# A change to a kernel

A Trainium2 kernel in raw Bass. Each change is traced through the code before it is run; then its result is given, and at the end why.

## The inputs

From the reference program:

~~~python
D_MODEL = 2048
BATCH = 1
SEQ = 256
DEPTH = 1
DEC_BATCH = 1
DEC_SEQ = 256
PAST_LEN = 128
RET_HEADS = 8
RET_DK = 128
RET_DV = 128
RET_QK = RET_HEADS * RET_DK
RET_WIDTH = RET_HEADS * RET_DV
CHUNK = 128
DIFF_HEADS = 8
DIFF_DQK = 64
DIFF_DV = 128
DIFF_QK = DIFF_HEADS * 2 * DIFF_DQK
DIFF_WIDTH = DIFF_HEADS * DIFF_DV
Q_BLOCK = 128
MIX_WIDTH = RET_WIDTH + DIFF_WIDTH
P_IN = 2 * RET_QK + 2 * RET_WIDTH + 2 * DIFF_QK + DIFF_WIDTH
PEER_HEADS = 8
PEER_NKEYS = 128
PEER_N = PEER_NKEYS * PEER_NKEYS
PEER_QDIM = 256
PEER_TOPK = 16
TOKEN_BLOCK = 128
EPS = 1e-6
kernel_name = "hybrid_retention_diffattn_peer_encoder"
_drawn_inputs = setup_inputs
def setup_inputs(seed: int = 0) -> dict:
    key = jax.random.key(seed)
    ks = jax.random.split(key, 32)
    f32 = jnp.float32
    nrm = lambda k, shape, s: jax.random.normal(k, shape, f32) * s
    base_logit = jnp.log(2.0 ** (5.0 + jnp.arange(RET_HEADS, dtype=f32)) - 1.0)
    return {
        "x_prompt": nrm(ks[0], (BATCH, SEQ, D_MODEL), 1.0),
        "x_sample": nrm(ks[1], (DEC_BATCH, DEC_SEQ, D_MODEL), 1.0),
        "c_prompt": nrm(ks[2], (BATCH, D_MODEL), 1.0),
        "c_sample": nrm(ks[3], (DEC_BATCH, D_MODEL), 1.0),
        "ada_w": nrm(ks[4], (DEPTH, D_MODEL, 6 * D_MODEL), 0.5 * D_MODEL ** -0.5),
        "ada_b": nrm(ks[5], (DEPTH, 6 * D_MODEL), 0.02),
        "mix_pre_w": 1.0 + nrm(ks[6], (DEPTH, D_MODEL), 0.02),
        "mix_post_w": 1.0 + nrm(ks[7], (DEPTH, D_MODEL), 0.02),
        "ffn_pre_w": 1.0 + nrm(ks[8], (DEPTH, D_MODEL), 0.02),
        "ffn_post_w": 1.0 + nrm(ks[9], (DEPTH, D_MODEL), 0.02),
        "w_in": nrm(ks[10], (DEPTH, D_MODEL, P_IN), D_MODEL ** -0.5),
        "w_out": nrm(ks[11], (DEPTH, MIX_WIDTH, D_MODEL), MIX_WIDTH ** -0.5),
        "ret_decay_fwd": base_logit[None] + nrm(ks[12], (DEPTH, RET_HEADS), 0.1),
        "ret_decay_bwd": base_logit[None] + nrm(ks[13], (DEPTH, RET_HEADS), 0.1),
        "ret_gn_w": 1.0 + nrm(ks[14], (DEPTH, RET_WIDTH), 0.02),
        "diff_lambda_q1": nrm(ks[15], (DEPTH, DIFF_DQK), 0.1),
        "diff_lambda_k1": nrm(ks[16], (DEPTH, DIFF_DQK), 0.1),
        "diff_lambda_q2": nrm(ks[17], (DEPTH, DIFF_DQK), 0.1),
        "diff_lambda_k2": nrm(ks[18], (DEPTH, DIFF_DQK), 0.1),
        "diff_subln_w": 1.0 + nrm(ks[19], (DEPTH, DIFF_DV), 0.02),
        "peer_w_query": nrm(ks[20], (DEPTH, D_MODEL, PEER_HEADS * PEER_QDIM), D_MODEL ** -0.5),
        "peer_sub_keys": nrm(ks[21], (DEPTH, PEER_HEADS, 2, PEER_NKEYS, PEER_QDIM // 2), (PEER_QDIM // 2) ** -0.5),
        "peer_u": nrm(ks[22], (DEPTH, PEER_N, D_MODEL), D_MODEL ** -0.5),
        "peer_v": nrm(ks[23], (DEPTH, PEER_N, D_MODEL), D_MODEL ** -0.5),
    }
def setup_inputs(seed=0):
    import zlib
    import numpy as np
    out = dict(_drawn_inputs(seed))
    spreads = {}
    factors = {'ffn_post_w': 8.0, 'ret_gn_w': 2.908}
    for name, (base, spread) in spreads.items():
        noise = np.random.default_rng([zlib.crc32(name.encode()), seed]).standard_normal(out[name].shape)
        drawn = base * np.exp(spread * noise) if base else spread * noise
        out[name] = __import__('jax').numpy.asarray(drawn.astype(out[name].dtype))
    for name, factor in factors.items():
        out[name] = (out[name] * factor).astype(out[name].dtype)
    return out
~~~

## The kernel

This version passes the check below. Parts that the changes do not touch are left out, as marked.

~~~python
import math
import numpy as np
P = 128
D = 2048
KD = D // P
SEQ = 256
GROUPS = 2
TPG = SEQ // P
NT = GROUPS * TPG
T = NT * P
HEADS = 8
DQK = 64
MODS = 6
# ... lines 14 to 21 left out
NKEYS = 128
TOPK = 16
# ... lines 24 to 27 left out
GATHERED = 1
DT = NT - GATHERED
ND = DT * P
RING = 4
HALF = D // 2
PAIRS = NKEYS // 2
def build_program(nc, x, ct, c_rows, ada_w, ada_wt, ada_b, rows, w_t, w_v, w_o, w_q, keys_t, decay, lams, post1, pre2, post2,
                  u_t, u_tab, v_tab, ident_c, dist_c, alibi_c, iota_c, out, mod_d, silu_d, g_d, w_d):
# ... lines 36 to 40 left out
    ds = bass.ds
    with ExitStack() as ctx:
        def sbuf(name, shape, dtype=f32):
            return ctx.enter_context(nc.sbuf_tensor("sb_" + name, shape, dtype))
# ... lines 45 to 50 left out
        big_x, big_h, big_m, big_w = (arena[:, a:a + n] for a, n in zip((X0, H0, M0, W0), sizes))
        small = sbuf("small", [P, 11264])
        def placed(name, at, shape, dtype=f32):
            return nc.alloc_sbuf_tensor_at("sb_" + name, shape, dtype, offset=base + 4 * at)
        def rounded(name, at, shape):
            return placed(name, at, shape, f32r)
# ... lines 57 to 63 left out
        slab_t = big_w[:, 0:8192].rearrange("p (k c) -> p k c", k=KD)
        slab_v = big_w[:, 8192:14336].rearrange("p (k c) -> p k c", k=KD)
        def carver(arena):
            at = [0]
            def take(n):
                at[0] += n
                assert at[0] <= arena.shape[1], at[0]
                return arena[:, at[0] - n:at[0]]
            return take
        take = carver(small)
# ... lines 74 to 80 left out
        ret_p = take(GROUPS * 512).rearrange("p (g s t) -> p g s t", g=GROUPS, s=TPG)
# ... lines 82 to 85 left out
        take = carver(small)
        keys_sb = take(2 * PEER_HEADS * NKEYS)
# ... lines 88 to 92 left out
        eidx = small[:, 8192:8704].bitcast(u32).rearrange("p (t s) -> p t s", t=NT)
        gates = small[:, 8704:9216].rearrange("p (t s) -> p t s", t=NT)
        mod_rows = small[0:GROUPS, 0:2 * NB].rearrange("g (r n) -> g r n", r=2)
        cols_in = small[:, 6 * NB + 256:6 * NB + 384]
        lam_in = small[:, 6 * NB:6 * NB + 4 * DQK].rearrange("p (v d) -> p v d", v=4)
        bias_rows = small[0:GROUPS, 3 * NB:5 * NB].rearrange("g (r n) -> g r n", r=2)
        ada_ring = [big_w[:, 0:8192], big_h]
        silu_r, silu_re = (small[0:GROUPS * KD, a:a + P] for a in (4096, 4096 + P))
        silu_b = big_x[:, 0:GROUPS * D].rearrange("p (g d) -> p g d", g=GROUPS)
# ... lines 102 to 115 stand in the diff
        at += 2 * D
        g_ring = arena[:, at:at + 2 * ND].rearrange("p (r n) -> p r n", r=2)
        gelu_sb = arena[:, at + 2 * ND:at + 4 * ND].rearrange("p (r n) -> p r n", r=2)
        w_ring = arena[:, at + 4 * ND:at + 6 * ND].rearrange("p (r n) -> p r n", r=2)
        at += 6 * ND
        raw_hi = rounded("raw_hi", at, [P, 2, D])
        raw_lo = rounded("raw_lo", at + 2 * D, [P, 2, D])
        at = W0 + D
        h2_hi = rounded("h2_hi", at, [P, KD, ND])
        h2_lo = rounded("h2_lo", at + KD * ND, [P, KD, ND])
# ... lines 126 to 128 left out
        y_dense = arena[:, at + 12 * ND:at + 12 * ND + DT * D].rearrange("p (t d) -> p t d", t=DT)
        acc = big_h[:, 0:D]
        gate2_sb, post2_sb, out_sb, out2_sb = (small[:, i * D:(i + 1) * D] for i in range(4))
# ... lines 132 to 137 left out
        lg_all = take(2 * HEADS)
        lg_t = [take(2 * HEADS) for _ in range(3)]
# ... lines 140 to 146 left out
        coef = take(4 * 2).rearrange("p (u m) -> p u m", u=4)
        iota = sbuf("iota", [P, NKEYS])
        iota16 = iota[:, 0:TOPK]
        stage = [take(RING).bitcast(u32) for _ in range(2)]
        hid = take(RING)
# ... lines 152 to 155 left out
        mod_cols = hid_all.rearrange("p (g c) -> p g c", g=GROUPS)
        mod_part = take(4 * 8).rearrange("p (s g c) -> p s g c", s=2, g=GROUPS)
# ... lines 158 to 171 left out
        pick = take(2 * NT * TOPK).rearrange("p (m t k) -> p m t k", m=2, t=NT)
        soft_e = take(NT * TOPK)
        pair_id = take(NT * TOPK).rearrange("p (t k) -> p t k", t=NT)
        psum = ctx.enter_context(nc.psum_tensor("ps_all", [P, 8 * NB], f32))
        def bank(i):
            return psum[:, i * NB:(i + 1) * NB]
        names = """consts rows_in x_in cols_in sumsq silu_e silu colsT cols_ev a1_cols lg_e lam_e lg_rdy
            silu_rows silu_out silu_in col_in0 col_in1 col_in2 col_in3 col_a col_used late_cols late_t late_row late_out bias_in
# ... lines 180 to 188 stand in the diff
        S = {n: semaphore("s_" + n) for n in names}
        block = ctx.enter_context(nc.Block())
        def wait(eng, name, value):
            if not isinstance(value, int) or value > 0:
                eng.wait_ge(S[name], value)
        def wait_alone(eng, name, value):
            wait(eng, name, value)
            eng.sem_inc(S["spare"], 1)
        PRE1, GN, SUB = 4 * KD, 5 * KD, 5 * KD + HEADS
# ... lines 198 to 201 left out
        def _(sp):
# ... lines 203 to 205 left out
            sp.dma_start(iota[:, :], iota_c).then_inc(S["consts"], 16)
            sp.dma_start(lg_all, decay.partition_broadcast(P)).then_inc(S["rows_in"], 16)
            sp.dma_start(lam_in, lams.partition_broadcast(P)).then_inc(S["rows_in"], 16)
            sp.dma_start(cols_in[MOD_ROWS:MOD_ROWS + KD + HEADS + 1, :], rows).then_inc(S["cols_in"], 16)
            def ada_load(n, r):
                sp.dma_start(ada_ring[r], ada_w[ds(n, 1)].rearrange("a p k n -> p (a k) n")).then_inc(S[f"ada_in{r}"], 16)
                sp.dma_start(bias_rows[:, r, :], ada_b[:, ds(n * NB, NB)].partition_broadcast(GROUPS)).then_inc(S[f"ada_in{r}"], 16)
            def mod_store(n, r):
                sp.wait_ge(S["ada_row"], n + 1)
                sp.dma_start(mod_d[:, ds(n * NB, NB)], mod_rows[:, r, :]).then_inc(S[f"mod_out{r}"], 16)
# ... lines 216 to 221 left out
            with sp.Fori(0, ADA_BLOCKS // 2 - 1) as i:
# ... lines 223 to 230 left out
            for g in range(GROUPS):
                sp.dma_start(cols_in[g * 2 * KD:(g + 1) * 2 * KD, :],
                             mod_d[g, 0:2 * D].rearrange("(r c) -> r c", c=P)).then_inc(S["cols_in"], 16)
            def slab_loads(h):
                wait(sp, "proj", 8 * (h - 1) + 4)
                sp.dma_start(slab_t, w_t[ds(h, 1)].rearrange("a p k n -> p (a k) n")).then_inc(S["w_t_in"], 16)
# ... lines 237 to 239 left out
                sp.dma_start(alibi, alibi_c[ds(h - 1, 1)].rearrange("a p t k -> p (a t) k")).then_inc(S["alibi_in"], 16)
                wait(sp, "proj", 8 * (h - 1) + 8)
                sp.dma_start(slab_v, w_v[ds(h, 1)].rearrange("a p k n -> p (a k) n")).then_inc(S["w_v_in"], 16)
# ... lines 243 to 246 left out
            sp.dma_start(dist, dist_c).then_inc(S["rows_in"], 16)
            slab_loads(1)
            with sp.Fori(2, HEADS) as h:
                slab_loads(h)
            sp.wait_ge(S["dif_sd"], 4 * (HEADS - 1))
            sp.dma_start(alibi, alibi_c[HEADS - 1]).then_inc(S["alibi_in"], 16)
            def wo_load(n, r):
                sp.dma_start(wo_ring[r], w_o[ds(n, 1)].rearrange("a p k n -> p (a k) n")).then_inc(S[f"wo_in{r}"], 16)
# ... lines 255 to 263 stand in the diff
                    .then_inc(S["bias_in"], 16)
            for t in range(NT):
                sp.dma_start(x_sb[:, t, :], x[t * P:(t + 1) * P, :]).then_inc(S["x_in"], 16)
            sp.wait_ge(S["late_row"], 1)
            for g in range(GROUPS):
# ... lines 269 to 287 stand in the diff
                    sp.wait_ge(S["q_mm"], 2 * (i * 2 + r - 1))
                    sp.dma_start(wq_ring[r], w_q[ds(i * 2 + r, 1)].rearrange("a p k n -> p (a k) n")).then_inc(S[f"wq_in{r}"], 16)
            for t in range(DT):
                sp.wait_ge(S["g_ev"], 32 * (t + 1) + 4)
                sp.dma_start(g_d[:, :, t * P:(t + 1) * P].rearrange("i j n -> j i n"), table_sb).then_inc(S["g_out"], 16)
            sp.wait_ge(S["g_out"], 16 * DT + 1)
            def u_load(n, r):
                wait(sp, "raw_lo", n - 1)
                sp.dma_start(raw_ring[:, r, :], u_t[ds(n, 1)].rearrange("a p d -> p (a d)")).then_inc(S[f"ru_in{r}"], 16)
            def g_load(n, r):
                wait(sp, "w_rdy", n + 1)
                sp.dma_start(g_ring[:, r, :], g_d[ds(n, 1)].rearrange("a p n -> p (a n)")).then_inc(S[f"rg_in{r}"], 16)
            def up_store(n, r):
                sp.wait_ge(S["w_rdy"], n + 3)
                sp.dma_start(w_d[ds(n, 1)].rearrange("a p n -> p (a n)"), w_ring[:, r, :]).then_inc(S[f"w_out{r}"], 16)
# ... lines 303 to 307 left out
            with sp.Fori(1, NKEYS // 2 - 1) as i:
# ... lines 309 to 312 left out
            for r in range(2):
                g_load(NKEYS - 2 + r, r)
                up_store(NKEYS - 4 + r, r)
            for r in range(2):
                up_store(NKEYS - 2 + r, r)
            for r in range(2):
                sp.wait_ge(S[f"w_out{r}"], 16 * NKEYS // 2)
            def down_loads(half, m, r, n):
                wait(sp, "raw_lo", NKEYS + n - 1)
                v = v_tab[ds(m * 2 * P, 2 * P), ds(half * HALF, HALF)].rearrange("(e p) d -> p e d", e=2)
                sp.dma_start(raw_ring[:, r, :].rearrange("p (e d) -> p e d", e=2), v).then_inc(S[f"rv_in{r}"], 16)
                wait(sp, "wlo", n - 1)
                sp.dma_start(wraw_ring[:, r, :, :], w_d[ds(2 * m, 2)].rearrange("e p n -> p e n")).then_inc(S[f"rw_in{r}"], 16)
            sp.wait_ge(S["up_mm"], NKEYS)
            for r in range(2):
                down_loads(0, r, r, r)
            with sp.Fori(1, PAIRS // 2) as i:
                for r in range(2):
                    down_loads(0, 2 * i + r, r, 2 * i + r)
            with sp.Fori(0, PAIRS // 2) as i:
                for r in range(2):
                    down_loads(1, 2 * i + r, r, PAIRS + 2 * i + r)
            sp.wait_ge(S["gr_used"], 2 * SLOTS + RING)
            sp.dma_start(post2_sb, post2.partition_broadcast(P)).then_inc(S["fin_in"], 16)
            for t in range(NT):
                g = t // TPG
                if t % TPG == 0:
                    wait(sp, "y", t)
                    sp.dma_start(gate2_sb, mod_d[g:g + 1, 5 * D:6 * D].partition_broadcast(P)).then_inc(S["fin_in"], 16)
# ... lines 342 to 345 left out
        def _(pe):
            mm = nc.tensor.matmul
            def ada_block(i, r):
# ... lines 349 to 351 left out
                for k in range(KD):
                    last = mm(bank(r)[0:GROUPS, :], silu_c[:, k * GROUPS:(k + 1) * GROUPS], ada_ring[r][:, k, :],
# ... lines 354 to 358 left out
            with pe.Fori(1, ADA_BLOCKS // 2) as i:
# ... lines 360 to 363 left out
            n_rows = MOD_ROWS + KD + HEADS + 1
# ... lines 365 to 373 left out
            def project(h, n):
# ... lines 375 to 382 left out
                for k in range(KD):
                    if n < 4:
                        last = mm(bank(n), slab_t[:, k, n * P:(n + 1) * P], h_t[:, k, :], start=k == 0, stop=k == KD - 1)
# ... lines 386 to 389 left out
            def ret_scores(a, g):
                wait(pe, "proj_ev", 8 * a + 2)
                wait(pe, "out_te", 2 * (a - 1) + g + 1)
# ... lines 393 to 476 left out
            with pe.Fori(2, HEADS) as h:
                head_step(h, h - 1)
            head_step(None, HEADS - 1)
            def wo_block(i, r):
                wait(pe, f"wo_in{r}", 16 * (i + 1))
                wait(pe, "wo_dve" if r else "wo_act", NT * i)
                for t in range(NT):
                    for k in range(KD):
                        last = mm(bank(4 * r + t)[:, 0:WOC], mix_t[:, k, t * P:(t + 1) * P], wo_ring[r][:, k, :],
                                  start=k == 0, stop=k == KD - 1)
                    last.then_inc(S["wo_mm"], 1)
            pe.wait_ge(S["out_te"], 2 * HEADS)
# ... lines 489 to 493 left out
            with pe.Fori(1, D // WOC // 2) as i:
                for r in range(2):
                    wo_block(i, r)
            pe.wait_ge(S["wo_act"], NT * D // WOC // 2)
            for t in range(NT):
                pe.wait_ge(S["h2"], t + 1)
                for kk in range(4):
                    wait(pe, "h2tr_ev", 4 * (t - 1) + kk + 1)
# ... lines 502 to 504 left out
                    last.then_inc(S["h2tr"], 1)
            def route_head(i, r):
                hd = i * 2 + r
                wait(pe, f"wq_in{r}", 16 * (i + 1))
                for m in range(2):
                    wait(pe, "q_ev", 2 * (hd - 1) + m + 1)
                    for k in range(KD):
                        last = mm(bank(m), wq_ring[r][:, k, m * P:(m + 1) * P], h2_t[:, k, :], start=k == 0, stop=k == KD - 1)
                    last.then_inc(S["q_mm"], 1)
                for m in range(2):
                    wait(pe, "q_ev", 2 * hd + m + 1)
                    wait(pe, "sc_dve", 2 * (hd - 2) + m + 1)
                    for t in range(NT):
                        last = mm(bank(2 + m + 4 * r)[:, t * P:(t + 1) * P], qt_sb[:, m, t * P:(t + 1) * P],
                                  keys_sb[:, ds((2 * hd + m) * NKEYS, NKEYS)], start=True, stop=True)
                    last.then_inc(S["sc_mm"], 1)
            pe.wait_ge(S["h2tr_ev"], 4 * NT)
# ... lines 522 to 524 left out
            with pe.Fori(1, PEER_HEADS // 2) as i:
                for r in range(2):
                    route_head(i, r)
            pe.wait_ge(S["g_fin"], 1)
            for v, src in enumerate((slot_keys[:, 0], slot_keys[:, 1], gates)):
                for t in range(DT):
                    last = nc.tensor.transpose(bank(4 + v)[:, t * P:(t + 1) * P], src[:, GATHERED + t, :], ident[:, :])
            last.then_inc(S["bs_t"], 1)
            pe.wait_ge(S["bs_ev"], 1)
            with pe.Fori(0, DT * P // 16) as i:
                for s in range(4):
                    n = i * 4 + s
# ... lines 537 to 543 stand in the diff
                (a_hi, a_lo), (b_hi, b_lo) = parts
                mm(b, a_hi, b_hi, start=start, stop=False)
                mm(b, a_hi, b_lo, start=False, stop=False)
                return mm(b, a_lo, b_hi, start=False, stop=stop)
            pe.wait_ge(S["h2_lo"], 1)
            with pe.Fori(0, NKEYS // 2) as i:
                for r in range(2):
                    n = 2 * i + r
                    wait(pe, "raw_lo", n + 1)
                    wait(pe, "gelu", n + 1)
                    for k in range(KD):
                        e = slice(k * P, (k + 1) * P)
                        last = split_products(bank(4 + r)[:, 0:ND], ((raw_hi[:, r, e], raw_lo[:, r, e]), (h2_hi[:, k, :], h2_lo[:, k, :])),
                                              k == 0, k == KD - 1)
                    last.then_inc(S["up_mm"], 1)
            def down_pair(n, r, first, final):
                wait(pe, "raw_lo", NKEYS + n + 1)
                wait(pe, "wlo", n + 1)
                for e in range(2):
                    start, stop = first and e == 0, final and e == 1
                    for t in range(DT):
                        toks = slice(t * P, (t + 1) * P)
                        hi, lo = w_hi[:, r, e, toks], w_lo[:, r, e, toks]
                        for w, vs in ((hi, raw_hi), (hi, raw_lo), (lo, raw_hi)):
                            for b in range(2):
                                cols_ = slice(e * HALF + b * NB, e * HALF + (b + 1) * NB)
                                last = mm(bank(2 * t + b), w, vs[:, r, cols_], start=start and w is hi and vs is raw_hi,
                                          stop=stop and w is lo)
                last.then_inc(S["down_mm"], 1)
            for half in range(2):
                if half:
                    pe.wait_ge(S["down_ev"], 2 * DT)
                for r in range(2):
                    down_pair(half * PAIRS + r, r, r == 0, False)
                with pe.Fori(1, PAIRS // 2 - 1) as i:
# ... lines 579 to 583 left out
        def _(act):
# ... lines 585 to 599 left out
            for k in range(0, KD, 2):
                act.wait_ge(S["xtr"], k + 1)
                for g in range(GROUPS):
# ... lines 603 to 610 left out
            def evacuate(h, n):
                wait(act, "proj", 8 * h + n + 1)
                if n < 4:
                    wait(act, "ret_s" if n < 2 else "dif_s", 2 * h if n < 2 else 4 * h)
                    dst = (k_t, q_t, dk_t, dq_t)[n]
                    acti(dst, bank(n), ACT.Copy, scale=P ** -0.5 if n == 0 else 1.0).then_inc(S["proj_ev"], 1)
# ... lines 617 to 640 left out
            def out_evacuate(a, w):
                wait_alone(act, "out_t", 2 * a + w + 1)
                scale = sub_w if w else cols[:, ds(GN + a, 1)]
                acti(mix_t[:, ds(a + w * HEADS, 1), :].rearrange("p a t -> p (a t)"), bank(4 + w), ACT.Copy, scale=scale)\
                    .then_inc(S["out_te"], 1)
# ... lines 646 to 671 left out
            with act.Fori(2, HEADS) as h:
                head_step(h, h - 1)
            head_step(None, HEADS - 1)
            def wo_evacuate(i):
                for t in range(NT):
                    wait_alone(act, "wo_mm", (2 * i) * NT + t + 1)
                    acti(o_sb[:, t, ds(2 * i * WOC, WOC)], bank(t)[:, 0:WOC], ACT.Copy).then_inc(S["wo_act"], 1)
            with act.Fori(0, D // WOC // 2) as i:
                wo_evacuate(i)
            act.wait_ge(S["wo_dve"], NT * D // WOC // 2)
            act.wait_ge(S["wo_act"], NT * D // WOC // 2)
            junk = psum[:, 4 * NB:8 * NB]
            for t in range(NT):
                wait(act, "o_sq", t)
                acti(junk, o_sb[:, t, :], ACT.Square, accum_out=ss_x[:, t:t + 1]).then_inc(S["o_sq"], 1)
            def h2_evacuate(t):
                for kk in range(4):
                    act.wait_ge(S["h2tr"], 4 * t + kk + 1)
                    acti(h2_t[:, 4 * kk:4 * kk + 4, t * P:(t + 1) * P], bank(kk).rearrange("p (j c) -> p j c", j=4), ACT.Copy)\
                        .then_inc(S["h2tr_ev"], 1)
            act.wait_ge(S["o_sq"], NT)
            for t in range(NT):
                act.wait_ge(S["x1"], t + 1)
                wait(act, "x1_sq", t)
                acti(junk, x_sb[:, t, :], ACT.Square, accum_out=ss_x[:, 4 + t:5 + t]).then_inc(S["x1_sq"], 1)
# ... lines 697 to 707 left out
            with act.Fori(1, PEER_HEADS // 2) as i:
# ... lines 709 to 712 left out
            acti(h2_hi[:, :, :], h2_t[:, :, GATHERED * P:T], ACT.Copy).then_inc(S["h2_hi"], 1)
            act.wait_ge(S["sc_dve"], 2 * PEER_HEADS)
            acti(psum[:, 0:D], o_sb[:, 0, :], ACT.Copy).then_inc(S["h2_ps"], 1)
            act.wait_ge(S["bs_t"], 1)
            acti(by_slot, psum[:, 4 * NB:7 * NB].rearrange("p (v n) -> p v n", v=3)[:, :, 0:ND], ACT.Copy).then_inc(S["bs_ev"], 1)
            act.wait_ge(S["h2_lo"], 1)
            with act.Fori(0, DT) as t:
                with act.Fori(0, P // 16) as q:
                    for s in range(4):
# ... lines 722 to 728 stand in the diff
                wait(act, f"{sem}_in{r}", count)
                return acti(raw_hi[:, r, :], raw_ring[:, r, :], ACT.Copy)
            def up_gelu(n, r):
                wait(act, "up_mm", n + 1)
                wait(act, "w_rdy", n + 1)
                acti(gelu_sb[:, r, :], bank(4 + r)[:, 0:ND], ACT.Gelu).then_inc(S["gelu"], 1)
            for r in range(2):
                high_part(r, r, "ru", 16).then_inc(S["raw_hi"], 1)
            with act.Fori(1, NKEYS // 2) as i:
                for r in range(2):
                    n = 2 * i + r
                    wait(act, "up_mm", n - 1)
                    high_part(n, r, "ru", 16 * (i + 1)).then_inc(S["raw_hi"], 1)
                    up_gelu(n - 2, r)
            for r in range(2):
                up_gelu(NKEYS - 2 + r, r)
            act.wait_ge(S["hid_rdy"], SLOTS // RING + 1)
            acti(hid_all, hid_all, ACT.Gelu).then_inc(S["hid_gelu"], 1)
            def down_parts(n, r, uses):
                wait(act, "down_mm", n - 1)
                high_part(n, r, "rv", 16 * (uses + 1)).then_inc(S["raw_hi"], 1)
                wait(act, f"rw_in{r}", 16 * (uses + 1))
                acti(w_hi[:, r, :, :], wraw_ring[:, r, :, :], ACT.Copy).then_inc(S["whi"], 1)
            def down_evacuate(half):
                act.wait_ge(S["down_mm"], (half + 1) * PAIRS)
                for t in range(DT):
# ... lines 755 to 758 left out
            with act.Fori(1, PAIRS // 2) as i:
# ... lines 760 to 764 left out
            with act.Fori(1, PAIRS // 2) as i:
# ... lines 766 to 768 left out
            act.wait_ge(S["down_ev"], 4 * DT)
            act.wait_ge(S["gr_used"], 2 * SLOTS + RING)
# ... lines 771 to 774 left out
        def _(dve):
            vec = nc.vector
            chain = [0]
            def link(ins):
                chain[0] += 1
                ins.then_inc(S["dve"], 1)
                dve.wait_ge(S["dve"], chain[0])
# ... lines 782 to 790 left out
            def rsqrt(link, out_, v, y, a):
                link(vec.tensor_scalar(a.bitcast(i32), v.bitcast(i32), 1, None, ALU.logical_shift_right))
                link(vec.tensor_scalar(y.bitcast(i32), a.bitcast(i32), -1.0, float(RSQRT_MAGIC), ALU.mult, ALU.add))
                for n in range(4):
                    link(vec.scalar_tensor_tensor(a, y, -0.5, y, ALU.mult, ALU.mult))
                    link(vec.tensor_tensor(a, a, v, ALU.mult))
                    link(vec.scalar_tensor_tensor(out_ if n == 3 else y, a, 1.5, y, ALU.add, ALU.mult))
            RSQRT = 14
            dve.wait_ge(S["silu_e"], 1)
            link(vec.tensor_scalar(silu_e, silu_e, 1.0, None, ALU.add))
# ... lines 801 to 803 left out
            link(vec.tensor_scalar(silu_re, silu_re, 1.0, None, ALU.add))
# ... lines 805 to 811 left out
            link(vec.tensor_scalar(z, e, 2.0, None, ALU.add))
# ... lines 813 to 815 left out
            link(vec.tensor_scalar(e, q, 1.0 / 17, 1.0 / 15, ALU.mult, ALU.add))
            for n in (13, 11, 9, 7, 5, 3, 1):
                link(vec.tensor_tensor(e, e, q, ALU.mult))
                link(vec.tensor_scalar(e, e, 1.0 / n, None, ALU.add))
            link(vec.tensor_tensor(e, e, z, ALU.mult))
            link(vec.tensor_scalar(lg_all, lg_all, 0.0, None, ALU.min))
            link(vec.scalar_tensor_tensor(lg_all, e, -2.0, lg_all, ALU.mult, ALU.add))
            for n in range(2):
                last = vec.tensor_tensor_reduce(out=lam_in[:, 2 * n, :], in0=lam_in[:, 2 * n, :], in1=lam_in[:, 2 * n + 1, :],
                                                scale=1.0, scalar=0.0, op0=ALU.mult, op1=ALU.add, accum_out=lam_dot[:, n:n + 1])
# ... lines 826 to 828 left out
            vec.tensor_scalar(lam[:, 0:1], lam[:, 0:1], -LAM_INIT, None, ALU.add).then_inc(S["lg_rdy"], 1)
# ... lines 830 to 834 left out
            def ada_row(i, r):
                wait(dve, "ada_mm", i * 2 + r + 1)
                wait(dve, f"mod_out{r}", 16 * i)
                vec.tensor_tensor(mod_rows[:, r, :], bank(r)[0:GROUPS, :], bias_rows[:, r, :], ALU.add).then_inc(S["ada_row"], 1)
# ... lines 839 to 857 left out
            def decay_logs(a, link):
# ... lines 859 to 862 left out
                vec.scalar_tensor_tensor(decay_log, dist[:, 0, :], lg_h[:, 0:1], decay_log, ALU.mult, ALU.add).then_inc(S["dlog"], 1)
# ... lines 864 to 882 left out
            def dif_combine(a, u, link):
# ... lines 884 to 886 left out
                vec.tensor_scalar(coef[:, u, 1:2], coef[:, u, 1:2], lam[:, 0:1], None, ALU.mult)
                link(vec.tensor_scalar(attn[:, u, :], soft[:, u, 0, :], coef[:, u, 0:1], None, ALU.mult))
                vec.scalar_tensor_tensor(attn[:, u, :], soft[:, u, 1, :], coef[:, u, 1:2], attn[:, u, :], ALU.mult, ALU.add)\
                    .then_inc(S["dif_c"], 1)
            def ret_norm(a, g, link):
# ... lines 892 to 899 left out
                link(vec.tensor_scalar(nt_a[:, 0:TPG], mv[:, g * TPG:(g + 1) * TPG, 1], EPS, None, ALU.add))
# ... lines 901 to 908 left out
            def dif_norm(a, pair, link):
                wait(dve, "dif_sq", 4 * a + 2 * pair + 2)
                wait(dve, "out_t", 2 * a)
                link(vec.tensor_scalar(nt_a[:, 0:2], dif_ss[:, 2 * pair:2 * pair + 2], 1.0 / P, EPS, ALU.mult, ALU.add))
# ... lines 913 to 916 left out
            def silu_gate(h, t, link):
                wait(dve, "proj_ev", 8 * h + 5 + t)
                link(vec.tensor_scalar(e_g[:, t, :], e_g[:, t, :], 1.0, None, ALU.add))
                link(vec.reciprocal(e_g[:, t, :], e_g[:, t, :]))
                vec.tensor_tensor(gate[:, t, :], e_g[:, t, :], bank(t)[:, P:2 * P], ALU.mult).then_inc(S["gate"], 1)
            def late_pieces(h, pieces):
                for n in pieces:
                    c, half, place = n // 2, n % 2, n % 4
                    w = col_ring[:, place, :]
                    silu = [silu_b[:, g, half * PIECE:(half + 1) * PIECE] for g in range(GROUPS)]
                    wait(dve, f"col_in{place}", 16 * (h * (PIECES // 4) + n // 4 + 1))
                    wait(dve, "col_used", h * PIECES + n)
                    vec.tensor_tensor_reduce(out=products, in0=w, in1=silu[0], scale=1.0, scalar=0.0, op0=ALU.mult, op1=ALU.add,
                                             accum_out=mod_part[:, half, 0, c:c + 1]).then_inc(S["col_a"], 1)
                    wait(dve, "col_a", h * PIECES + n + 1)
                    vec.tensor_tensor_reduce(out=w, in0=w, in1=silu[1], scale=1.0, scalar=0.0, op0=ALU.mult, op1=ALU.add,
                                             accum_out=mod_part[:, half, 1, c:c + 1]).then_inc(S["col_used"], 1)
            def late_sums(h, link):
                wait(dve, "col_used", (h + 1) * PIECES)
                dve.sem_inc(S["spare"], 1)
                link(vec.tensor_tensor(mod_cols[:, :, ds(h * 8, 8)], mod_part[:, 0, :, :], mod_part[:, 1, :, :], ALU.add))
# ... lines 938 to 975 left out
            PER_HEAD = 1 + 4 + 8 + 2 * (3 + RSQRT + 1) + 2 * (1 + RSQRT) + 8 + 2
            with dve.Fori(2, HEADS) as h:
                c = Chain(chain[0] - 2 * PER_HEAD, h, PER_HEAD)
                head_step(h, h - 1, c)
                c.done()
            chain[0] += (HEADS - 2) * PER_HEAD
            dve.sem_inc(S["late_cols"], 1)
            head_step(None, HEADS - 1, plain)
# ... lines 984 to 989 stand in the diff
                    vec.tensor_copy(o_sb[:, t, ds((2 * i + 1) * WOC, WOC)], bank(4 + t)[:, 0:WOC]).then_inc(S["wo_dve"], 1)
            dve.wait_ge(S["o_sq"], NT)
# ... lines 992 to 1000 stand in the diff
                    dve.wait_ge(S["x_in"], 16 * 2 * NT)
                    vec.tensor_tensor(x_sb[:, t, :], x_sb[:, t, :], o_sb[:, t, :], ALU.add).then_inc(S["x1"], 1)
                for tt in range(TPG):
                    t = g * TPG + tt
                    dve.wait_ge(S["x1_sq"], t + 1)
                    link(vec.tensor_scalar(nt_a[:, 0:1], ss_x[:, 4 + t:5 + t], 1.0 / D, EPS, ALU.mult, ALU.add))
                    rsqrt(link, rstd_x[:, 4 + t:5 + t], nt_a[:, 0:1], nt_y[:, 0:1], nt_b[:, 0:1])
                    link(vec.scalar_tensor_tensor(o_sb[:, t, :], x_sb[:, t, :], rstd_x[:, 4 + t:5 + t], scale2_sb, ALU.mult, ALU.mult))
                    vec.tensor_tensor(o_sb[:, t, :], o_sb[:, t, :], shift2_sb, ALU.add).then_inc(S["h2"], 1)
                dve.wait_ge(S["h2"], TPG * (g + 1))
                dve.sem_inc(S["grp_done"], 1)
# ... lines 1012 to 1026 left out
            def route_head(i, r, link):
                hd = i * 2 + r
                for m in range(2):
                    b = bank(2 + m + 4 * r)
                    wait_alone(dve, "sc_mm", 2 * hd + m + 1)
                    top16(lambda t: b[:, t * P:(t + 1) * P], lambda t: masked[:, t, 0:NKEYS], top_v[:, m], top_i[:, m], link)\
# ... lines 1033 to 1036 left out
                link(vec.tensor_tensor(cand.rearrange("p t (i j) -> p t i j", i=TOPK), top_v[:, 0].unsqueeze(3).to_broadcast(pairs),
                                       top_v[:, 1].unsqueeze(2).to_broadcast(pairs), ALU.add), alone=True)
                link(top16(lambda t: cand[:, t, :], lambda t: masked[:, t, :], best_v, best_p, link))
                hot = onehot.rearrange("p (t k i) -> p t k i", t=NT, k=TOPK)
                for m in range(2):
# ... lines 1042 to 1044 left out
                    link(vec.tensor_tensor(hot, part_f.rearrange("p (t k) -> p t k", t=NT).unsqueeze(3).to_broadcast(pairs),
                                           iota16.unsqueeze(1).unsqueeze(1).to_broadcast(pairs), ALU.is_equal))
                    link(vec.tensor_tensor(hot, hot, top_if[:, m].unsqueeze(2).to_broadcast(pairs), ALU.mult))
                    link(vec.tensor_reduce(pick[:, m], hot, axis=AX, op=ALU.add))
                link(vec.scalar_tensor_tensor(pair_id.rearrange("p t k -> p (t k)"), pick[:, 0].rearrange("p t k -> p (t k)"),
                                              float(NKEYS), pick[:, 1].rearrange("p t k -> p (t k)"), ALU.mult, ALU.add), alone=True)
                for m in range(2):
                    vec.tensor_copy(slot_keys[:, m, :, ds(hd * TOPK, TOPK)], pick[:, m])
                vec.tensor_copy(eidx[:, :, ds(hd * TOPK, TOPK)], pair_id)
                link(vec.tensor_tensor(gates[:, :, ds(hd * TOPK, TOPK)], best_v, best_v[:, :, 0:1].to_broadcast([P, NT, TOPK]),
                                       ALU.subtract))
            PER_ROUTE = 3 * 3 + 4 + 10 + 1 + 0
            with dve.Fori(0, PEER_HEADS // 2) as i:
# ... lines 1058 to 1061 left out
            chain[0] += PEER_HEADS * PER_ROUTE
            dve.sem_inc(S["gl_in"], 1)
            dve.wait_ge(S["gl_exp"], 1)
            by_head = gates.rearrange("p t (h k) -> p (t h) k", k=TOPK)
            sums = soft_e[:, 0:NT * PEER_HEADS]
            link(vec.tensor_reduce(sums, by_head, axis=AX, op=ALU.add))
            link(vec.reciprocal(sums, sums))
            link(vec.tensor_tensor(by_head, by_head, sums.unsqueeze(2).to_broadcast([P, NT * PEER_HEADS, TOPK]), ALU.mult))
# ... lines 1070 to 1086 stand in the diff
            def up_weights(n, r, uses):
                wait(dve, "gelu", n + 3)
                wait(dve, f"rg_in{r}", 16 * (uses + 1))
                wait(dve, f"w_out{r}", 16 * uses)
                vec.tensor_tensor(w_ring[:, r, :], gelu_sb[:, r, :], g_ring[:, r, :], ALU.mult).then_inc(S["w_rdy"], 1)
            def dot(i, j):
                if j == 0:
                    wait_alone(dve, "hid_rdy", i + 1)
                wait(dve, f"gr_in{j}", 16 * (i + 1))
                vec.tensor_tensor_reduce(out=gather_ring[:, j, :], in0=gather_ring[:, j, :], in1=psum[:, 0:D], scale=1.0, scalar=0.0,
                                         op0=ALU.mult, op1=ALU.add, accum_out=hid[:, j:j + 1]).then_inc(S["gr_used"], 1)
            def dots_done(i):
                wait_alone(dve, "gr_used", (i + 2) * RING)
                vec.tensor_copy(hid_all[:, ds(i * RING, RING)], hid).then_inc(S["hid_rdy"], 1)
# ... lines 1101 to 1105 left out
            for j in range(2, RING):
# ... lines 1107 to 1110 left out
            with dve.Fori(1, SLOTS // RING) as i:
                for j in range(RING):
                    n = i * RING + j
                    wait(dve, "up_mm", n - 1)
# ... lines 1115 to 1118 left out
            for r in range(2):
                up_weights(NKEYS - 2 + r, r, NKEYS // 2 - 1)
# ... lines 1121 to 1123 left out
            def down_low(n, r):
                wait(dve, "down_mm", n - 1)
                low_part(NKEYS + n, r)
                wait(dve, "whi", n + 1)
                vec.tensor_tensor(w_lo[:, r, :, :], wraw_ring[:, r, :, :], w_hi[:, r, :, :].bitcast(f32), ALU.subtract).then_inc(S["wlo"], 1)
            def accumulate(i, j):
                wait(dve, f"gr_in{j}", 16 * (SLOTS // RING + i + 1))
                wait_alone(dve, "gr_used", SLOTS + RING + i * RING + j)
                vec.scalar_tensor_tensor(acc, gather_ring[:, j, :], hid_all[:, ds(i * RING + j, 1)], acc, ALU.mult, ALU.add)\
                    .then_inc(S["gr_used"], 1)
            for j in range(RING):
                down_low(j, j % 2)
                accumulate(0, j)
            with dve.Fori(1, SLOTS // RING) as i:
                for j in range(RING):
                    down_low(i * RING + j, j % 2)
                    accumulate(i, j)
            dve.wait_ge(S["acc_sq"], NT)
            link(vec.tensor_scalar(nt_a[:, 0:NT], ss_out[:, 0:NT], 1.0 / D, EPS, ALU.mult, ALU.add))
            rsqrt(link, nt_y[:, 4:4 + NT], nt_a[:, 0:NT], nt_y[:, 0:NT], nt_b[:, 0:NT])
            for t in range(NT):
# ... lines 1145 to 1151 left out
                vec.tensor_tensor(o, o, x_sb[:, t, :], ALU.add).then_inc(S["y"], 1)
        @block.gpsimd
        def _(pool):
            def gathers(table, before, i, parity):
                nc.gpsimd.tensor_copy(stage[parity], eidx[:, 0, ds(i * RING, RING)]).then_inc(S["stage"], 1)
                wait_alone(pool, "stage", before + i + 1)
                for j in range(RING):
                    wait_alone(pool, "gr_used", (before + i) * RING + j + 1)
# ... lines 1160 to 1164 left out
            for g in range(GROUPS):
                pool.dma_start(silu_b[:, g, :], silu_d[g:g + 1, :].partition_broadcast(P)).then_inc(S["silu_in"], 16)
            pool.wait_ge(S["silu_in"], 32)
            def piece_loads(h, first):
                for n in range(PIECES):
                    if first and n < 4:
                        pass
                    else:
                        wait(pool, "col_used", h * PIECES + n - 3)
                    pool.dma_start(col_ring[:, n % 4, :], ada_wt[ds(h, 1), n // 2, :, n % 2, :].rearrange("a p k -> p (a k)"))\
                        .then_inc(S[f"col_in{n % 4}"], 16)
# ... lines 1176 to 1181 stand in the diff
                    for parity in range(2):
                        gathers(table, before, 2 * i + parity, parity)
_INS = ["x", "ct", "c_rows", "ada_w", "ada_wt", "ada_b", "rows", "w_t", "w_v", "w_o", "w_q", "keys_t", "decay", "lams", "post1", "pre2", "post2",
        "u_t", "u_tab", "v_tab", "ident", "dist", "alibi", "iota"]
def constants():
    s = np.arange(P)[:, None]
    rel = np.arange(384)[None, :] - P - s
    dist = np.stack([np.maximum(rel, 0), np.maximum(-rel, 0)], 1).astype(np.float32)
    slopes = 2.0 ** (-8.0 * np.arange(1, HEADS + 1) / HEADS)
# ... lines 1191 to 1193 left out
    return {"ident": np.eye(P, dtype=np.float32), "dist": dist, "alibi": alibi,
            "iota": np.tile(np.arange(NKEYS, dtype=np.float32), (P, 1))}
def lay_out(i):
    w_in = i["w_in"][0].reshape(KD, P, 7, HEADS, P)
    rq, rk, rv, rg, dq, dk, dv = (w_in[:, :, n] for n in range(7))
    def heads(*mats):
        return np.stack(mats, 3).transpose(2, 1, 0, 3, 4).reshape(HEADS, P, KD, len(mats) * P)
    def blocks(w, n):
        return w.reshape(KD, P, w.shape[1] // n, n).transpose(2, 1, 0, 3)
    a = {
        "x": np.concatenate([i["x_prompt"][0], i["x_sample"][0]], 0),
        "ct": np.concatenate([i["c_prompt"], i["c_sample"]], 0).reshape(GROUPS, KD, P).transpose(2, 1, 0).reshape(P, -1),
        "c_rows": np.concatenate([i["c_prompt"], i["c_sample"]], 0).reshape(GROUPS * KD, P),
        "ada_w": blocks(i["ada_w"][0][:, 0:2 * D], NB),
        "ada_wt": i["ada_w"][0][:, 2 * D:].T.reshape(HEADS, 8, P, 2, PIECE),
        "ada_b": i["ada_b"],
        "rows": np.concatenate([i["mix_pre_w"][0].reshape(KD, P), i["ret_gn_w"][0].reshape(HEADS, P), i["diff_subln_w"]], 0),
# ... lines 1211 to 1217 left out
        "post1": i["mix_post_w"], "pre2": i["ffn_pre_w"], "post2": i["ffn_post_w"],
        "u_t": i["peer_u"][0].reshape(NKEYS, NKEYS, KD, P).transpose(0, 3, 2, 1).reshape(NKEYS, P, -1),
# ... lines 1220 to 1222 left out
def kernel(**inputs):
# ... lines 1224 to 1229 left out
    for name in _INS:
        a = np.ascontiguousarray(laid[name])
        arrays[f"in_{name}"] = a
        args.append(nc.dram_tensor(f"in_{name}", a.shape, mybir.dt.from_np(a.dtype), kind="ExternalInput").ap())
    out = nc.dram_tensor("out_0", (T, D), mybir.dt.float32, kind="ExternalOutput").ap()
    mod_d = nc.dram_tensor("mod_scratch", (GROUPS, MODS * D), mybir.dt.float32).ap()
    silu_d = nc.dram_tensor("silu_scratch", (GROUPS, D), mybir.dt.float32).ap()
    g_d = nc.dram_tensor("table_scratch", (NKEYS, P, ND), mybir.dt.float32).ap()
    w_d = nc.dram_tensor("weights_scratch", (NKEYS, P, ND), mybir.dt.float32).ap()
    build_program(nc, *args, out, mod_d, silu_d, g_d, w_d)
    got = run_bass_kernel_spmd(nc, [arrays], core_ids=[0]).results[0]["out_0"]
    return got[0:SEQ][None], got[SEQ:T][None]
~~~

## The check

Each version is built for the chip and then run in the instruction-level simulator with its race detector on. The run must end, and the outputs must be finite and agree with the reference within bounds. A version can fail by a data race, a semaphore race, a deadlock, NaN or inf, wrong values, a read of memory that it has not written, or a refusal by the build. The simulator fills memory that was never written with NaN and refuses most reads of bytes that still belong to an earlier tile.

## Change 1, to the kernel above

~~~diff
--- before.py
+++ after.py
@@ -102,14 +102,14 @@
         col_ring = big_x[:, GROUPS * D:GROUPS * D + 4 * PIECE].rearrange("p (r d) -> p r d", r=4)
         ada_ring = [a.rearrange("p (k n) -> p k n", k=KD) for a in ada_ring]
         wo_ring = [big_w[:, i * KD * WOC:(i + 1) * KD * WOC].rearrange("p (k n) -> p k n", k=KD) for i in range(2)]
-        post1_sb, pre2_sb = (big_w[:, i * D:(i + 1) * D] for i in (0, 1))
-        gate1_sb, scale2_sb, shift2_sb = (big_w[:, i * D:(i + 1) * D] for i in (4, 5, 6))
+        post1_sb, pre2_sb = (small[:, i * D:(i + 1) * D] for i in (1, 2))
+        coefs = [[big_w[:, i * D:(i + 1) * D] for i in (4, 5, 6)], [small[:, 3 * D:4 * D], small[:, 4 * D:5 * D], big_w[:, 0:D]]]
         wq_ring = [big_w[:, 4096:8192], big_w[:, 8192:12288]]
         wq_ring = [w.rearrange("p (k n) -> p k n", k=KD) for w in wq_ring]
         h2_t = placed("h2_t", M0, [P, KD, T])
         gather_ring = small[:, 0:RING * D].rearrange("p (r d) -> p r d", r=RING)
         by_slot = small[:, 0:3 * ND].rearrange("p (v n) -> p v n", v=3)
-        hot = small[:, 9216:11264].rearrange("p (r v x k) -> p r v x k", r=2, v=2, x=4)
+        hot = small[:, 2048:6144].rearrange("p (r v x k) -> p r v x k", r=4, v=2, x=4)
         table_sb = arena[:, H0 + D:H0 + D + NKEYS * P].rearrange("p (i n) -> p i n", i=NKEYS)
         at = H0 + D
         raw_ring = placed("raw_ring", at, [P, 2, D])
@@ -180,9 +180,9 @@
             ada_in0 ada_in1 ada_mm ada_row mod_out0 mod_out1 xs xtr xtr_act xtr_dve
             w_t_in w_v_in alibi_in proj proj_ev gate
             dlog dtab ret_s ret_pd ret_v ret_n dif_s dif_sd dif_m dif_e dif_c dif_t dif_te dif_v dif_sq dif_n out_t out_te
-            wo_in0 wo_in1 wo_mm wo_act wo_dve coef_in o_sq x1 x1_sq h2 grp_done h2tr h2tr_ev
+            wo_in0 wo_in1 wo_mm wo_act wo_dve coef_in coef o_sq x1 x1_sq h2 grp_done h2tr h2tr_ev
             wq_in0 wq_in1 key_in q_mm q_ev sc_mm sc_dve gl_in gl_exp eidx_rdy
-            h2_hi h2_lo g_fin bs_t bs_ev g_hot g_mm g_ev g_out ru_in0 ru_in1 rg_in0 rg_in1 raw_hi raw_lo up_mm gelu w_rdy w_out0 w_out1
+            h2_hi h2_lo g_fin bs_t bs_ev g_ones g_hot g_mm g_ev g_out ru_in0 ru_in1 rg_in0 rg_in1 raw_hi raw_lo up_mm gelu w_rdy w_out0 w_out1
             h2_ps stage gr_in0 gr_in1 gr_in2 gr_in3 gr_used hid_rdy hid_gelu slot_w
             rv_in0 rv_in1 rw_in0 rw_in1 whi wlo down_mm down_ev acc_sq y y_out fin_in
             dve act spare""".split()
@@ -255,9 +255,9 @@
             sp.wait_ge(S["proj"], 8 * HEADS)
             for r in range(2):
                 wo_load(r, r)
-            def coef_load(g):
-                for dst, v in ((gate1_sb, 2), (shift2_sb, 3), (scale2_sb, 4)):
-                    sp.dma_start(dst, mod_d[g:g + 1, v * D:(v + 1) * D].partition_broadcast(P)).then_inc(S["coef_in"], 16)
+            def coef_load(g, n):
+                v = (2, 4, 3)[n]
+                sp.dma_start(coefs[g][n], mod_d[g:g + 1, v * D:(v + 1) * D].partition_broadcast(P)).then_inc(S["coef_in"], 16)
             sp.wait_ge(S["col_used"], HEADS * PIECES)
             for g in range(GROUPS):
                 sp.dma_start(mod_bias[g * LATE:(g + 1) * LATE, :], ada_b[0, 2 * D:MODS * D].rearrange("(c p) -> c p", p=P))\
@@ -269,19 +269,20 @@
                 sp.dma_start(mod_d[g, 2 * D:MODS * D].rearrange("(c p) -> c p", p=P), mod_late[g * LATE:(g + 1) * LATE, :])\
                     .then_inc(S["late_out"], 16)
             sp.wait_ge(S["late_out"], 32)
-            coef_load(0)
+            sp.wait_ge(S["out_te"], 2 * HEADS)
+            sp.dma_start(post1_sb, post1.partition_broadcast(P)).then_inc(S["coef_in"], 16)
+            sp.dma_start(pre2_sb, pre2.partition_broadcast(P)).then_inc(S["coef_in"], 16)
+            for g, n in ((0, 0), (0, 1), (1, 0), (1, 1), (0, 2)):
+                coef_load(g, n)
             with sp.Fori(1, D // WOC // 2) as i:
                 for r in range(2):
                     sp.wait_ge(S["wo_mm"], (i * 2 + r - 1) * NT)
                     wo_load(i * 2 + r, r)
             sp.wait_ge(S["wo_mm"], D // WOC * NT)
-            sp.dma_start(post1_sb, post1.partition_broadcast(P)).then_inc(S["coef_in"], 16)
-            sp.dma_start(pre2_sb, pre2.partition_broadcast(P)).then_inc(S["coef_in"], 16)
+            coef_load(1, 2)
             sp.dma_start(wq_ring[0], w_q[0]).then_inc(S["wq_in0"], 16)
             sp.dma_start(keys_sb, keys_t).then_inc(S["key_in"], 16)
             sp.wait_ge(S["grp_done"], 1)
-            coef_load(1)
-            sp.wait_ge(S["grp_done"], 2)
             sp.dma_start(wq_ring[1], w_q[1]).then_inc(S["wq_in1"], 16)
             with sp.Fori(1, PEER_HEADS // 2) as i:
                 for r in range(2):
@@ -537,7 +538,7 @@
                     wait(pe, "g_hot", n + 1)
                     wait(pe, "g_ev", n + 1)
                     for x in range(4):
-                        last = mm(bank(4 + s)[:, x * P:(x + 1) * P], hot[:, s % 2, 1, x, :], hot[:, s % 2, 0, x, :],
+                        last = mm(bank(4 + s)[:, x * P:(x + 1) * P], hot[:, s, 1, x, :], hot[:, s, 0, x, :],
                                   start=True, stop=True)
                     last.then_inc(S["g_mm"], 1)
             def split_products(b, parts, start, stop):
@@ -722,7 +723,7 @@
                         n = t * 32 + q * 4 + s
                         if s == 0:
                             wait_alone(act, "g_out", 16 * t + 1)
-                        wait_alone(act, "g_mm", n + 3)
+                        wait_alone(act, "g_mm", n + 5)
                         acti(table_sb[:, :, ds(q * 16 + s * 4, 4)], bank(4 + s).rearrange("p (x i) -> p i x", x=4), ACT.Copy)\
                             .then_inc(S["g_ev"], 1)
             def high_part(n, r, sem, count):
@@ -984,6 +985,10 @@
             dve.wait_ge(S["late_t"], 1)
             dve.wait_ge(S["bias_in"], 32)
             vec.tensor_tensor(mod_late, bank(7)[:, 0:P], mod_bias, ALU.add).then_inc(S["late_row"], 1)
+            dve.wait_ge(S["coef_in"], 16 * 7)
+            for g in range(GROUPS):
+                vec.tensor_tensor(coefs[g][0], coefs[g][0], post1_sb, ALU.mult).then_inc(S["coef"], 1)
+                vec.scalar_tensor_tensor(coefs[g][1], coefs[g][1], 1.0, pre2_sb, ALU.add, ALU.mult).then_inc(S["coef"], 1)
             with dve.Fori(0, D // WOC // 2) as i:
                 for t in range(NT):
                     wait_alone(dve, "wo_mm", (2 * i + 1) * NT + t + 1)
@@ -992,9 +997,10 @@
             link(vec.tensor_scalar(nt_a[:, 0:NT], ss_x[:, 0:NT], 1.0 / D, EPS, ALU.mult, ALU.add))
             rsqrt(link, rstd_x[:, 0:NT], nt_a[:, 0:NT], nt_y[:, 0:NT], nt_b[:, 0:NT])
             for g in range(GROUPS):
-                dve.wait_ge(S["coef_in"], 16 * (5 + 3 * g))
-                link(vec.tensor_tensor(gate1_sb, gate1_sb, post1_sb, ALU.mult))
-                vec.scalar_tensor_tensor(scale2_sb, scale2_sb, 1.0, pre2_sb, ALU.add, ALU.mult)
+                gate1_sb, scale2_sb, shift2_sb = coefs[g]
+                dve.wait_ge(S["coef"], 2 * GROUPS)
+                if g:
+                    dve.wait_ge(S["coef_in"], 16 * 8)
                 for tt in range(TPG):
                     t = g * TPG + tt
                     link(vec.scalar_tensor_tensor(o_sb[:, t, :], o_sb[:, t, :], rstd_x[:, t:t + 1], gate1_sb, ALU.mult, ALU.mult))
@@ -1070,17 +1076,16 @@
             dve.sem_inc(S["g_fin"], 1)
             dve.wait_ge(S["h2_hi"], 1)
             vec.tensor_tensor(h2_lo[:, :, :], h2_t[:, :, GATHERED * P:T], h2_hi[:, :, :].bitcast(f32), ALU.subtract).then_inc(S["h2_lo"], 1)
-            for name, n in (("g_ev", 4), ("g_mm", 2), ("g_out", 1), ("gelu", 2), ("gr_used", RING), ("hid_rdy", 1), ("w_rdy", 2)):
+            for name, n in (("g_ev", 4), ("g_mm", 4), ("g_out", 1), ("gelu", 2), ("gr_used", RING), ("hid_rdy", 1), ("w_rdy", 2)):
                 dve.sem_inc(S[name], n)
             dve.wait_ge(S["bs_ev"], 1)
             with dve.Fori(0, DT * P // 16) as i:
                 for s in range(4):
                     wait_alone(dve, "g_mm", i * 4 + s + 1)
-                    for x in range(4):
-                        tok = [by_slot[:, v, ds(i * 16 + s * 4 + x, 1)] for v in range(3)]
-                        vec.tensor_scalar(hot[:, s % 2, 0, x, :], iota[:, :], tok[0], None, ALU.is_equal)
-                        last = vec.tensor_scalar(hot[:, s % 2, 1, x, :], iota[:, :], tok[1], tok[2], ALU.is_equal, ALU.mult)
-                    last.then_inc(S["g_hot"], 1)
+                    shape = [P, 2, 4, NKEYS]
+                    vec.tensor_tensor(hot[:, s, :, :, :], iota[:, :].unsqueeze(1).unsqueeze(1).to_broadcast(shape),
+                                      by_slot[:, 0:2, ds(i * 16 + s * 4, 4)].unsqueeze(3).to_broadcast(shape), ALU.is_equal)\
+                        .then_inc(S["g_ones"], 1)
             def low_part(n, r):
                 wait(dve, "raw_hi", n + 1)
                 vec.tensor_tensor(raw_lo[:, r, :], raw_ring[:, r, :], raw_hi[:, r, :].bitcast(f32), ALU.subtract).then_inc(S["raw_lo"], 1)
@@ -1176,6 +1181,12 @@
             piece_loads(0, True)
             with pool.Fori(1, HEADS) as h:
                 piece_loads(h, False)
+            with pool.Fori(0, DT * P // 16) as i:
+                for s in range(4):
+                    wait_alone(pool, "g_ones", i * 4 + s + 1)
+                    gate_of = by_slot[:, 2, ds(i * 16 + s * 4, 4)].unsqueeze(2).to_broadcast([P, 4, NKEYS])
+                    nc.gpsimd.tensor_tensor(hot[:, s, 1, :, :], hot[:, s, 1, :, :], gate_of, ALU.mult).then_inc(S["g_hot"], 1)
+            pool.wait_ge(S["g_mm"], DT * P // 4 + 4)
             pool.wait_ge(S["g_hot"], DT * P // 4)
             for before, table in ((0, u_tab), (SLOTS // RING, v_tab)):
                 with pool.Fori(0, SLOTS // RING // 2) as i:
~~~

### Trace

1. Hunks in order.
- Layout: `post1_sb`, `pre2_sb` move to small[2048:4096] and [4096:6144]. `coefs[0]` is big_w[8192:14336] in order gate1, scale2, shift2. `coefs[1]` is small[6144:8192], small[8192:10240], big_w[0:2048]. `hot` moves from small[9216:11264] (r=2) to small[2048:6144] (r=4).
- Names: new semaphores `coef` and `g_ones`.
- SP: `coef_load(g, n)`; seven loads after `out_te`, an eighth after `wo_mm`; the `grp_done` 2 wait goes.
- PE: `hot[:, s % 2 ...]` becomes `hot[:, s ...]`.
- ACT: `g_mm` threshold n+3 becomes n+5.
- DVE: coefficients are formed before the w_o loop, counted on `coef`; seed of `g_mm` 2 becomes 4; eight `tensor_scalar` ops become one `tensor_tensor` counted on `g_ones`.
- Pool: a new multiply loop increments `g_hot`; a new wait on `g_mm`.

2. Do the early loads into small hit live head scratch? Small holds `ret_p` and the other per-head tiles, some on unprinted lines. SP now has `sp.wait_ge(S["out_te"], 2 * HEADS)`, 16. Each `out_evacuate` increments once, so 16 means every head's output has been transposed and evacuated; the printed scores, decay, soft and norm work feeds those transposes. The late-modulation pieces are covered by `col_used` HEADS*PIECES, and `mod_late`/`mod_bias` by `late_row` and `late_out` 32. The individual scratch offsets are left out; every printed user precedes one of these waits.

3. Loads into big_w. With two w_o rings of 16*WOC columns and coefficients formerly loaded at 8192 upward during the w_o loop, the ring must end by 8192 (WOC = 256 is consistent). `coefs[0]` lies above it, in the old `slab_v`, released by `proj` 8*HEADS. `coefs[1][2]` at 0:2048 lies in w_o ring 0, and `coef_load(1, 2)` follows `sp.wait_ge(S["wo_mm"], D // WOC * NT)`. `wq_ring[0]` is 4096:8192, disjoint from it. Closed.

4. Does `wq_ring[1]`, 8192:12288, overwrite coefficients now that `grp_done` 2 is gone? It covers `coefs[0][0]` and `coefs[0][1]` only. Group 0's reads of those end before `dve.wait_ge(S["h2"], TPG * (g + 1))` and the `grp_done` increment. Group 1 reads small and big_w[0:2048]. SP's retained wait for 1 suffices.

5. Mapping: `(2, 4, 3)[n]` gives gate1 from 2, scale2 from 4, shift2 from 3. The old code paired gate1/2, shift2/3, scale2/4. The unpacking `gate1_sb, scale2_sb, shift2_sb = coefs[g]` agrees.

6. Counts on `coef_in`. Loads are post1, pre2, (0,0), (0,1), (1,0), (1,1), (0,2): seven, 112. DVE waits for 16*7. Could the eighth load's increments meet that wait? The Trainium skill's DMA page warns that two DMAs sharing a semaphore can satisfy an intermediate threshold out of order. Here the eighth is issued only after all `wo_mm`; PE's block i=1, r=1 waits `wo_dve` NT*1, and DVE raises `wo_dve` only after passing the 112 wait. So the eighth is strictly later, and the 112 wait needs all seven in full. Group 1 waits for 128, covering shift2.

7. Does this placement deadlock? DVE blocks on 112 before evacuating w_o. SP's path there needs `out_te` 16, `late_row`, `late_out`, all raised before DVE's new wait. The rest of the w_o loads follow the coefficient loads on SP and do not feed them. It moves.

8. DVE read-after-write: four ops each increment `coef`, and DVE waits `coef` >= 4 in each group before reading. The removed `link` used static chain numbering at trace time, so `chain[0]` stays consistent. post1 and pre2 are last read there.

9. Later users of the small regions: `keys_sb` takes small[0:2048], below all of them. `qt_sb` and routing scratch are written after `h2`, so after group 1's coefficient reads; `eidx`/`gates` at 8192:9216 are written by DVE itself after linked reads, on a path through `h2`, PE and `sc_mm`.

10. `hot` at 2048:6144. `by_slot` is 3*384 = 1152 columns, disjoint. Earlier tenants there are routing scratch and possibly `slot_keys` (offset left out). PE's transposes read `slot_keys` before `bs_t`, ACT waits `bs_t`, and DVE waits `bs_ev` before its first `hot` write. `qt_sb` readers end before `sc_dve`. Closed.

11. Run the table loop. `g_mm` starts at 4.
- n=0: DVE needs 1, writes slot 0, `g_ones`=1; Pool needs 1, multiplies `hot[:, 0, 1]`, `g_hot`=1; PE needs `g_hot` 1 and `g_ev` 1 (seed 4), writes bank 4, `g_mm`=5; ACT needs 5.
- n=3: DVE needs 4, the seed.
- n=4: DVE needs 5, matmul 0 complete, which itself followed Pool's multiply 0. Slot 0 is free.
- n=50: DVE needs 51 = 4+47, matmul 46, the last of slot 2. ACT needs 55 = matmul 50.
- n=95: DVE needs 96, matmul 91; ACT needs 100, the final total.
All reads of `hot` are ordered DVE, Pool, PE through counted completions.

12. Values and operand legality. Output [P,2,4,128] against iota with two zero-step dims and `by_slot[:, 0:2, 4 tokens]` with a zero-step last dim: three free dims, the same rank as the routing `is_equal`. Plane 0 is iota==key0, plane 1 iota==key1, then times `by_slot[:, 2]`, the gate: the old formulas. Pool operands are all SBUF and fp32, which GpSimd can reach; the in-place multiply keeps each element with its own core. All inputs start at partition 0.

13. Pool's gathers: `gather_ring` is small[0:8192], now covering `hot` as well as `by_slot`. Was the old `g_hot` 96 enough? It would leave PE reading `hot`. The line `pool.wait_ge(S["g_mm"], DT * P // 4 + 4)` waits for 96+4 = 100, exactly seed plus all matmuls. The `g_hot` 96 wait then covers Pool's own `by_slot` reads. PE, ACT and SP need nothing from the gathers to reach 100, so no cycle.

14. Seed ordering: DVE's `sem_inc` of 4 precedes its own first wait, and PE's increments descend from that DVE via `g_ones` and Pool. No threshold can be met by an unordered pair. Two more semaphores leave the list, roughly 140 names, below the 256 on the core, of which some are reserved.

15. Nothing found breaks. The riskiest new access is the gather DMAs landing on `hot` while PE reads it, closed by the wait for `g_mm` 100; next is the early coefficient load over head scratch, closed by `out_te` 16, with residual doubt only from offsets not printed. The forecast is that the version passes.

Verdict before the run: it passes the check (chance of passing: 86 in 100).

### Result

The version passed the check.

## Why change 1 passed

A near version was refused by the build:

~~~text
AssertionError: tensor_tensor on nc.gpsimd: is_equal with in0 dt.float32, in1 dt.float32 and out dt.float32 has no Pool-engine datapath: with a floating-point out the Pool engine runs only pow, or add, subtract and mult on floating-point inputs (neuron-cc: NCC_IBIR766 "the Pool engine only supports pow/add/subtract/mult for float TensorTensor", or NCC_IXCG966 / NCC_IXCG083 when in0 is a 32- or 64-bit integer); use nc.vector.tensor_tensor
  line 1253, in kernel: build_program(nc, *args, out, mod_d, silu_d, g_d, w_d)
  line 1159, in build_program: @block.gpsimd
[cut]
~~~

From that version to this one (the hunks that bear on the fault; 5 others are left out):

~~~diff
--- before.py
+++ after.py
@@ -1084,8 +1083,8 @@
                 for s in range(4):
                     wait_alone(dve, "g_mm", i * 4 + s + 1)
-                    for x in range(4):
-                        key, weight = (by_slot[:, v, ds(i * 16 + s * 4 + x, 1)] for v in (1, 2))
-                        last = vec.tensor_scalar(hot[:, s % 2, 1, x, :], iota[:, :], key, weight, ALU.is_equal, ALU.mult)
-                    last.then_inc(S["g_hot"], 1)
+                    shape = [P, 2, 4, NKEYS]
+                    vec.tensor_tensor(hot[:, s, :, :, :], iota[:, :].unsqueeze(1).unsqueeze(1).to_broadcast(shape),
+                                      by_slot[:, 0:2, ds(i * 16 + s * 4, 4)].unsqueeze(3).to_broadcast(shape), ALU.is_equal)\
+                        .then_inc(S["g_ones"], 1)
             def low_part(n, r):
                 wait(dve, "raw_hi", n + 1)
@@ -1183,12 +1182,10 @@
             with pool.Fori(1, HEADS) as h:
                 piece_loads(h, False)
-            pool.wait_ge(S["bs_ev"], 1)
             with pool.Fori(0, DT * P // 16) as i:
                 for s in range(4):
-                    wait_alone(pool, "g_mm", i * 4 + s + 1)
-                    key = by_slot[:, 0, ds(i * 16 + s * 4, 4)].unsqueeze(2).to_broadcast([P, 4, NKEYS])
-                    nc.gpsimd.tensor_tensor(hot[:, s % 2, 0, :, :], iota[:, :].unsqueeze(1).to_broadcast([P, 4, NKEYS]), key, ALU.is_equal)\
-                        .then_inc(S["g_first"], 1)
-            pool.wait_ge(S["g_first"], DT * P // 4)
+                    wait_alone(pool, "g_ones", i * 4 + s + 1)
+                    gate_of = by_slot[:, 2, ds(i * 16 + s * 4, 4)].unsqueeze(2).to_broadcast([P, 4, NKEYS])
+                    nc.gpsimd.tensor_tensor(hot[:, s, 1, :, :], hot[:, s, 1, :, :], gate_of, ALU.mult).then_inc(S["g_hot"], 1)
+            pool.wait_ge(S["g_mm"], DT * P // 4 + 4)
             pool.wait_ge(S["g_hot"], DT * P // 4)
             for before, table in ((0, u_tab), (SLOTS // RING, v_tab)):
~~~

The place most likely to break is the new Pool work in the table loop. The key comparison stays on the Vector engine: `vec.tensor_tensor(hot[:, s, :, :, :], ... ALU.is_equal)` builds both one-hot planes. Pool gets only `nc.gpsimd.tensor_tensor(hot[:, s, 1, :, :], hot[:, s, 1, :, :], gate_of, ALU.mult)`.

The near version put the first plane's comparison on Pool, as `nc.gpsimd.tensor_tensor(..., key, ALU.is_equal)`. The build named float32 inputs and output and refused it. The deciding rule comes from the message: with a floating-point output, Pool runs only pow, or add, subtract and mult on floating-point inputs. Here `hot` and `gate_of` are float32 and the op is mult, so the operation is legal.

The split then needs a hand-over. DVE counts `g_ones`, Pool waits `i * 4 + s + 1` on it before scaling plane 1 in place, and PE waits on `g_hot`. One chain therefore covers both planes.

After the loop `pool.wait_ge(S["g_mm"], DT * P // 4 + 4)` keeps Pool's gathers off `hot` until PE's last matmul has read it. The near version has no such wait at that place, and the build refused it before it could run; the wait's effect is not tested. The pass was in the simulator, and no chip run is shown.

The trace in hindsight. The forecast was right. Steps 11 and 13 decided the ordering; their values 51, 55, 96 and 100 recount correctly.

Step 12 tested memory and dtype, "which GpSimd can reach", but never whether Pool runs the op, the rule that refused the near version.

False: step 7, "all raised before DVE's new wait": `late_out` comes from SP's DMAs issued after `late_row`, and nothing orders it before that wait; the no-deadlock conclusion stands. Step 14, "roughly 140 names": the printed list holds 131.

Step 3 guessed WOC; steps 2, 9 and 10 rested on left-out offsets. The pass settles those doubts for the simulator.

To carry over. When elementwise work moves to Pool, check the ALU op together with input and output dtypes, besides memory reach: a float32 `is_equal` `tensor_tensor` is refused there, while a float32 mult builds.
